# A change to a kernel

A Trainium2 kernel in Tile. Each change is traced through the code before it is run; then its result is given, and at the end why.

## The inputs

From the reference program:

~~~python
D_MODEL = 1024
BATCH = 1
SEQ = 1024
DEPTH = 2
DEC_BATCH = 1
DEC_SEQ = 32
PAST_LEN = 512
CHUNK = 64
HEAD_DIM = 64
H_A = 8
N_IDX_HEADS = 8
D_IDX = 64
TOPK_MAX = 256
T5_BUCKETS = 32
T5_MAX_DIST = 128
H_B = 8
DK_B = 64
DV_B = 64
CONV_B = 4
H_C = 8
DK_C = 32
DV_C = 64
H_D = 8
BAND_CHUNKS = 8
REL_CLIP = 128
D_FF = 2816
CONV_FF = 3
N_EVEN = (DEPTH + 1) // 2
N_ODD = DEPTH // 2
ALPHA = (2 * DEPTH) ** 0.25
BETA_INIT = (8 * DEPTH) ** -0.25
W_A = H_A * HEAD_DIM
W_B = H_B * DV_B
W_C = H_C * DV_C
W_D = H_D * HEAD_DIM
EVEN_SIZES = (W_A, W_A, W_A, N_IDX_HEADS * D_IDX, D_IDX, N_IDX_HEADS, 2 * H_B * DK_B + W_B, H_B, H_B, W_B)
ODD_SIZES = (H_C * DK_C, H_C * DK_C, W_C, H_C, H_C, W_C, 3 * W_D)
kernel_name = 'hybrid_dsa_gdn_mlstm_band_streaming_step'
~~~

The reference program's inputs, by name, type and shape:

~~~text
x_prompt: float32 [1, 1024, 1024]
x_sample: float32 [1, 32, 1024]
cache_a_k: float32 [1, 1, 512, 8, 64]
cache_a_v: float32 [1, 1, 512, 8, 64]
cache_a_kidx: float32 [1, 1, 512, 64]
state_b_s: float32 [1, 1, 8, 64, 64]
state_b_conv: float32 [1, 1, 3, 1536]
state_c_c: float32 [1, 1, 8, 32, 64]
state_c_n: float32 [1, 1, 8, 32]
state_c_m: float32 [1, 1, 8]
cache_d_k: float32 [1, 1, 512, 8, 64]
cache_d_v: float32 [1, 1, 512, 8, 64]
state_ffn_conv: float32 [2, 1, 2, 5632]
w_in_even: float32 [1, 1024, 4184]
w_out_even: float32 [1, 1024, 1024]
t5_bias: float32 [32, 8]
b_conv_w: float32 [1, 4, 1536]
b_a_log: float32 [1, 8]
b_dt_bias: float32 [1, 8]
b_norm_w: float32 [1, 64]
w_in_odd: float32 [1, 1024, 3088]
w_out_odd: float32 [1, 1024, 1024]
c_i_bias: float32 [1, 8]
c_f_bias: float32 [1, 8]
c_norm_w: float32 [1, 64]
d_rel_bias: float32 [1, 257, 8]
ln_mix_g: float32 [2, 1024]
ln_mix_b: float32 [2, 1024]
ln_ffn_g: float32 [2, 1024]
ln_ffn_b: float32 [2, 1024]
ffn_w_up: float32 [2, 1024, 5632]
ffn_conv_w: float32 [2, 3, 5632]
ffn_w_down: float32 [2, 2816, 1024]
~~~

## The kernel

This version passes the check below. Parts that the changes do not touch are left out, as marked.

~~~python
import numpy as np
from contextlib import ExitStack
import concourse.bass as bass
import concourse.tile as tile
from concourse import mybir
F32 = mybir.dt.float32
F32R = mybir.dt.float32r
I32 = mybir.dt.int32
BF16 = mybir.dt.bfloat16
U32 = mybir.dt.uint32
AF = mybir.ActivationFunctionType
ALU = mybir.AluOpType
AX = mybir.AxisListType
PSUM = bass.MemoryType.PSUM
T = 1056
GR = [(0, 384), (384, 384), (768, 288)]
TT = [(i * 128, 128) for i in range(8)] + [(1024, 32)]
GT = [(0, 1, 2), (3, 4, 5), (6, 7, 8)]
ALPHA = (2 * 2) ** 0.25
NF = 22
MT = 24 * T / 2.4
class Fill:
    def __init__(self, gen):
        self.gen, self.due, self.total = gen, 0.0, 0.0
    def run(self, ns):
        self.due += ns
        while self.due > 0 and self.gen:
            x = next(self.gen, None)
            if x is None:
                self.gen = None
                break
            self.due -= x
            self.total += x
def pipeline(units, depth, tick=lambda: None, gap=1):
    live = []
    units = iter(units)
    more = True
    since = gap
    while live or more:
        since += 1
        if more and len(live) < depth and (since > gap or not live):
            since = 1
            u = next(units, None)
            if u is None:
                more = False
            else:
                live.append(u)
        for u in live[::-1]:
            try:
                next(u)
# ... lines 51 to 56 stand in the diff
        nc = self.nc
        p = self.pool
        self.const = p("const", 1)
        self.wraw = p("wraw", 2)
        self.wsp = p("wsp", 3)
        self.tp = p("tp", 2)
        self.small = p("small", 2)
# ... lines 64 to 68 left out
        self.ident = self.const.tile([128, 128], F32, name="ident")
        nc.gpsimd.affine_select(self.ident, one, pattern=[[1, 128]], base=0, channel_multiplier=-1,
                                compare_op=ALU.is_equal, fill=0.0)
    def pool(self, name, bufs, space=bass.MemoryType.SB, es=None, side=None):
        return (es or self.es).enter_context(
            self.tc.tile_pool(name=name, bufs=bufs, space=space, side=side, reuse_waits="tile"))
    def split(self, hi, lo, src):
        self.nc.scalar.activation(hi, src, AF.Copy)
        self.nc.vector.tensor_tensor(lo, src, hi.bitcast(F32), op=ALU.subtract)
# ... lines 78 to 84 left out
        raw = self.wraw.tile([128, 1024], F32, name="wraw")
        nc.sync.dma_start(raw, ap)
        hi = self.wsp.tile([128, 1024], F32R, name="whi")
        lo = self.wsp.tile([128, 1024], F32R, name="wlo")
        self.split(hi, lo, raw)
        return hi, lo
    def t_tiles(self):
        return [[self.tp.tile([128, 2, 4, GR[g][1]], F32R, name=f"T{g}") for _ in range(2)] for g in range(3)]
    def dense(self, jobs, X, skew=0, hook=None):
# ... lines 94 to 139 left out
    def rsqrt(self, v, n, p, eps, mul=1.0):
        nc = self.nc
        sm = self.small
        a = sm.tile([128, n], F32, name=f"rsa{n}")
        y = sm.tile([128, n], F32, name=f"rsy{n}")
        t = sm.tile([128, n], F32, name=f"rst{n}")
        a, y, t = a[:p], y[:p], t[:p]
        nc.vector.tensor_scalar(a, v, mul, eps, op0=ALU.mult, op1=ALU.add)
        nc.vector.tensor_scalar(t.bitcast(I32), a.bitcast(I32), 1, None, op0=ALU.logical_shift_right)
        nc.vector.tensor_scalar(y.bitcast(I32), t.bitcast(I32), -1, 0x5f3759df, op0=ALU.mult, op1=ALU.add)
        nc.vector.tensor_scalar(a, a, -0.5, None, op0=ALU.mult)
        for _ in range(3):
            nc.vector.tensor_tensor(t, y, y, op=ALU.mult)
            nc.vector.tensor_tensor(t, t, a, op=ALU.mult)
            nc.vector.scalar_tensor_tensor(y, t, 1.5, y, op0=ALU.add, op1=ALU.mult)
        return y
    def ln_rows(self, r, p, gb):
# ... lines 157 to 162 left out
        rs = self.rsqrt(mv[:p, 1:2], 1, p, 1e-5)
        nc.vector.scalar_tensor_tensor(r[:p], r[:p], mv[:p, 0:1], gb[0][:p], op0=ALU.subtract, op1=ALU.mult)
        nc.vector.scalar_tensor_tensor(r[:p], r[:p], rs, gb[1][:p], op0=ALU.mult, op1=ALU.add)
    def ps(self):
        return self.pa.tile([128, 512], F32, name="pa")
# ... lines 168 to 180 left out
        nc, A = self.nc, self.A
# ... lines 182 to 271 left out
    def ev_copy(self, dst, scale=1.0, func=AF.Copy):
# ... lines 273 to 286 left out
                l = self.stage.tile([128, 384], F32R, name="sl")
# ... lines 288 to 296 left out
                l = self.stage.tile([128, 384], F32R, name="sl")
# ... lines 298 to 314 left out
    def att_cache(self, ck, D, j):
        nc = self.nc
        if True:
            for c in range(0, 512, 256):
                st = self.stage.tile([128, 384], F32, name="vst")
                h = self.stage.tile([128, 384], F32R, name="sh")
                l = self.stage.tile([128, 384], F32R, name="sl")
                nc.sync.dma_start(st[:, :256], ck[j, :, c:c + 256])
                self.split(h[:, :256], l[:, :256], st[:, :256])
                nc.sync.dma_start(D[1][0, j, :, 1024 + c:1280 + c], h[:, :256].bitcast(F32))
                nc.sync.dma_start(D[1][1, j, :, 1024 + c:1280 + c], l[:, :256].bitcast(F32))
    def odd_mlstm(self, X, D, e1, hook):
        nc, A = self.nc, self.A
# ... lines 328 to 375 left out
                F = gp.tile([8, T], F32, name="F")
# ... lines 377 to 497 left out
                sq = w2.tile([128, 8, 64], F32, name="sq")
# ... lines 499 to 521 left out
    def attend(self, D, vout, cv, tiles, bias, M):
# ... lines 523 to 541 left out
        def unit(h, t, k0, nk, nn, q, k, on, sm):
            j = h // 2
            r = slice(64 * (h % 2), 64 * (h % 2) + 64)
            t0, P = TT[t]
            nf = nk - nn
            cuts = [(c, min(512, nf - c)) for c in range(0, nf, 512)] + [(nf, nn)]
            s = ab.tile([128, 1024], F32, name="s", bufs=4)
            mx = self.small.tile([128, 4], F32, name="mx", bufs=4)
            for i, (c, n) in enumerate(cuts):
                p = self.ps()
                nc.tensor.matmul(p[:P, :n], q[:, t0:t0 + P], k[:, k0 + c:k0 + c + n], start=True, stop=False)
                nc.tensor.matmul(p[:P, :n], q[r, t0:t0 + P], KL[j][r, k0 + c:k0 + c + n], start=False, stop=True)
                nc.vector.tensor_tensor_reduce(
                    out=s[:P, c:c + n], in0=p[:P, :n], in1=bias(t, h, c if c < nf else None, n), scale=1.0,
                    scalar=mx[:P, i - 1:i] if i else 1e30, op0=ALU.add, op1=ALU.min, accum_out=mx[:P, i:i + 1])
            nc.scalar.activation(s[:P, :nk], s[:P, :nk], AF.Exp, bias=mx[:P, len(cuts) - 1:len(cuts)], scale=-1.0,
                                 accum_out=sm[:P, t, h % 2:h % 2 + 1])
            yield
            yield
            kt = [(c, min(128, nk - c)) for c in range(0, nk, 128)]
            pT = ab.tile([128, 8, 128], F32, name="pT")
            for b in range(0, len(kt), 4):
                p = self.ps()
                pv = p.rearrange("p (a q) -> p a q", q=128)
                nb = kt[b:b + 4]
                nfull = len([x for x in nb if x[1] == 128])
                for a, (c, n) in enumerate(nb):
                    nc.tensor.transpose(pv[:n, a, :P], s[:P, c:c + n], self.ident[:P, :P])
                if nfull:
                    self.copy(b % 8 == 4, pT[:, b:b + nfull, :P], pv[:, :nfull, :P])
                if nfull < len(nb):
                    n = nb[-1][1]
                    self.copy(b % 8 == 4, pT[:n, b + nfull, :P], pv[:n, nfull, :P])
            yield
            po = self.pmm.tile([128, 512], F32, name="mm")
            for i, (c, n) in enumerate(kt):
                nc.tensor.matmul(po[:P, 0:64], pT[:n, i, :P], V[j][:n, k0 // 128 + i, r],
                                 start=(i == 0), stop=(i == len(kt) - 1))
            self.copy(1, on[:P, t, h % 2], po[:P, 0:64])
        def units():
# ... lines 582 to 585 left out
                    on = ab.tile([128, 9, 2, 64], F32, name="on", bufs=1)
                    sm = self.small.tile([128, 9, 2], F32, name="sum")
# ... lines 588 to 597 left out
        def finish(j, on, sm):
# ... lines 599 to 604 left out
            for g in range(3):
                p = self.ps()
                o = 0
                for t in GT[g]:
                    P = TT[t][1]
# ... lines 610 to 614 left out
    def load_bias(self, es, name, far):
        nc, A = self.nc, self.A
# ... lines 617 to 619 left out
        H = {}
# ... lines 621 to 634 left out
    def band(self, D, M):
        nc, A = self.nc, self.A
        with ExitStack() as es:
# ... lines 638 to 644 left out
            def bias(t, h, c, n):
# ... lines 646 to 652 left out
    def out_proj(self, w, M, xsrc, l, rows, after):
        nc, A = self.nc, self.A
        for t, (t0, p) in enumerate(TT):
            nc.sync.dma_start(rows[t][:p], xsrc[t0:t0 + p])
        with ExitStack() as es:
# ... lines 658 to 662 left out
                raw = self.wraw.tile([128, 1024], F32, name="wraw")
# ... lines 664 to 668 left out
            for g in range(3):
                for t in GT[g]:
                    t0, p = TT[t]
                    o = t0 - GR[g][0]
                    for h in range(2):
# ... lines 674 to 681 left out
                        nc.vector.scalar_tensor_tensor(r, r, ALPHA, ps[:p], op0=ALU.mult, op1=ALU.add)
                    after(t, gb)
    def even(self, X, D, e1, hook):
        nc, A = self.nc, self.A
# ... lines 686 to 694 stand in the diff
            cp = self.pool("cv", 1, es=ce, side="right")
            cw = cp.tile([128, 12, 4], F32, name="cw")
            hi0 = cp.tile([128, 12, 3], F32, name="hi0")
            ho = cp.tile([128, 12, 6], F32, name="ho")
            nc.sync.dma_start(cw, A["b_cw"])
            nc.sync.dma_start(hi0, A["b_hist"])
            ie = ExitStack()
            ip = self.pool("ix", 1, es=ie, side="right")
            ge = ExitStack()
            gp = self.pool("ixg", 1, es=ge, side="right")
# ... lines 705 to 708 left out
            def ev0(g, ps):
                g0, n = GR[g]
                R = slice(96, 104)
# ... lines 712 to 722 left out
            def evq(j):
                def f(g, ps):
                    g0, n = GR[g]
                    for h in range(2):
                        r, o = slice(64 * h, 64 * h + 64), slice(64 - 64 * h, 128 - 64 * h)
                        q = qs[:, 2 * j + h, g0:g0 + n]
                        nc.scalar.activation(q[r], ps[r], AF.Copy, scale=0.125)
                        nc.vector.scalar_tensor_tensor(q[o], ps[r], 0.125, q[r].bitcast(F32),
                                                       op0=ALU.mult, op1=ALU.subtract)
                return f
# ... lines 733 to 738 stand in the diff
                        nc.gpsimd.tensor_copy(h[:, 1027:1030], hi0[:, m])
                    h = H[m]
                    if g < 2:
                        nc.scalar.activation(h[:, 3 + 384 * g:387 + 384 * g], ps, AF.Copy)
                        return
                    nc.scalar.activation(h[:, 771:1027], ps[:, :256], AF.Copy)
                    nc.scalar.activation(h[:, 1030:1062], ps[:, 256:288], AF.Copy)
                    nc.gpsimd.tensor_copy(ho[:, m, 0:3], h[:, 1024:1027])
                    nc.gpsimd.tensor_copy(ho[:, m, 3:6], h[:, 1059:1062])
                    c = cp.tile([128, 1059], F32, name="c")
                    nc.scalar.activation(c, h[:, 0:1059], AF.Copy, scale=cw[:, m, 0:1])
                    for j in (1, 2, 3):
                        nc.vector.scalar_tensor_tensor(c, h[:, j:j + 1059], cw[:, m, j:j + 1], c,
                                                       op0=ALU.mult, op1=ALU.add)
                    nc.scalar.activation(h[:, 0:1059], c, AF.Tanh, scale=0.5)
# ... lines 754 to 762 stand in the diff
                    st = self.stage.tile([128, 384], F32, name="vst")
                    nc.scalar.activation(st[:, :n], ps, AF.Tanh, scale=0.5)
                    nc.vector.scalar_tensor_tensor(Y["y"][:, j, g0:g0 + n], st[:, :n], 1.0, ps,
                                                   op0=ALU.add, op1=ALU.mult)
                return ev
            Y = {}
# ... lines 769 to 772 left out
            conv = len(jobs)
            jobs += [(W[17 + j], evz(j)) for j in range(4)]
            fill = Fill(self.dense(jobs, X, 2, hook))
            for c in range(0, 512, 256):
# ... lines 777 to 797 stand in the diff
        R = slice(96, 104)
        self.al = gp.tile([128, 2], F32, name="al")
        nc.sync.dma_start(self.al[R, 0:1], A["b_dt"])
        nc.sync.dma_start(self.al[R, 1:2], A["b_al"])
        nc.gpsimd.memset(S, 0.0)
    def gates(self, cp, gp, S, N, egl):
        nc, A = self.nc, self.A
        R = slice(96, 104)
# ... lines 806 to 814 left out
        nc.scalar.activation(e, e, AF.Exp, scale=-1.0)
        nc.scalar.activation(e, e, AF.Ln, bias=1.0)
# ... lines 817 to 821 left out
        last = gp.tile([128, 17], F32, name="last")
# ... lines 823 to 836 left out
        for t, (t0, P) in enumerate(TT):
            p = self.ps()
            nc.tensor.transpose(p[:P, 0:104], S[:, t0:t0 + P], self.ident[0:104, 0:104])
            nc.tensor.transpose(p[:P, 128:136], gc[R, t0:t0 + P], self.ident[R, R])
            nc.vector.tensor_copy(N[:P, t, 0:16], p[:P, 64:80])
            nc.vector.tensor_copy(N[:P, t, 16:24], p[:P, 128:136])
            nc.vector.tensor_copy(N[:P, t, 32:40], p[:P, 96:104])
        nc.vector.tensor_scalar(N[:, :, 0:8], N[:, :, 0:8], 8 ** -0.5, None, op0=ALU.mult)
# ... lines 845 to 850 stand in the diff
    def scores(self, ip, gp, qs, ki, N, fill):
        nc = self.nc
        sc = {}
        for t in self.SEL:
            nk = 544 if t == 8 else 128 * (t + 1)
            sc[t] = ip.tile([128, nk], F32, name=f"sc{t}"), nk
            if t == 8:
                nc.gpsimd.memset(sc[t][0], 0.0)
        def unit(t, c, n):
            s, nk = sc[t]
            t0, P = TT[t]
            o = c if t < 8 else (T + c if c < 512 else 1024)
            for h in range(8):
                r = slice(64 * (h % 2), 64 * (h % 2) + 64)
                p = self.ps()
                nc.tensor.matmul(p[:P, :n], qs[:, h, t0:t0 + P], ki[:, 0, o:o + n], start=True, stop=False)
                nc.tensor.matmul(p[:P, :n], qs[r, h, t0:t0 + P], ki[r, 1, o:o + n], start=False, stop=True)
                x = gp.tile([128, 512], F32, name="x", bufs=3)
                nc.scalar.activation(x[:P, :n], p[:P, :n], AF.Relu)
                w = N[:P, t, h:h + 1]
                if h == 0:
                    nc.vector.tensor_scalar(s[:P, c:c + n], x[:P, :n], w, 0.0, op0=ALU.mult, op1=ALU.add)
                else:
                    nc.vector.scalar_tensor_tensor(s[:P, c:c + n], x[:P, :n], w, s[:P, c:c + n],
                                                   op0=ALU.mult, op1=ALU.add)
                yield
            if t < 8 and c + n == nk:
                nc.vector.memset(s[0:64, nk - 64:nk], -3e38)
        pipeline((unit(t, c, min(512, sc[t][1] - c)) for t in self.SEL for c in range(0, sc[t][1], 512)), 2,
                 lambda: fill.run(700))
        return sc
# ... lines 882 to 888 stand in the diff
        thr = ip.tile([128, n], F32, name="thr")
        neg = ip.tile([128, n], F32, name="neg")
        cnt = ip.tile([128, n], F32, name="cnt")
        kc = ip.tile([128, n], F32, name="kc")
        k2 = ip.tile([128, n], F32, name="k2")
# ... lines 894 to 954 left out
        for i, t in enumerate(SEL):
            s, nk = sc[t]
            P = TT[t][1]
# ... lines 958 to 962 left out
            nc.vector.tensor_tensor_scan(cs, eq, eq, 0.0, op0=ALU.add, op1=ALU.max)
            nc.vector.scalar_tensor_tensor(eq, cs, cnt[:P, i:i + 1], eq, op0=ALU.is_le, op1=ALU.mult)
            nc.vector.scalar_tensor_tensor(eq, s[:P], th, eq, op0=ALU.is_gt, op1=ALU.add)
            nc.vector.tensor_scalar(mk, eq, 1.0, -1e30, op0=ALU.subtract, op1=ALU.mult)
            if t < 8:
# ... lines 968 to 977 stand in the diff
        cm = cp.tile([128, 4, 128], F32, name="cm")
        nc.sync.dma_start(cm, A["gmask"])
        nw = cp.tile([128, 1], F32, name="nw")
        nc.sync.dma_start(nw, A["b_nw"])
        nc.vector.tensor_scalar(nw, nw, 0.5, None, op0=ALU.mult)
        Ss = [cp.tile([128, 4, 128], F32, name=f"S{i}") for i in range(2)]
        nc.gpsimd.memset(Ss[0], 0.0)
# ... lines 985 to 1069 stand in the diff
                    p = self.ps()
                    pv = p.rearrange("p (h k t) -> p h k t", h=2, k=2)
                    for i in range(2):
                        h = 4 * b + 2 * i + a
# ... lines 1074 to 1144 stand in the diff
            for p_ in range(2 if t < 8 else 1):
                Lc = min(64, L)
                r = slice(64 * p_, 64 * p_ + Lc)
                ro = slice(64 - 64 * p_, 64 - 64 * p_ + Lc)
# ... lines 1149 to 1167 left out
                U = self.ps()
# ... lines 1169 to 1172 left out
                for a in range(2):
                    ra = slice(64 * a, 64 * a + 64)
                    nc.vector.tensor_tensor(S[ra, :, 64 * a:64 * a + 64], sd[ra],
                                            U[ra, 0:256].rearrange("p (j d) -> p j d", d=64), op=ALU.add)
                for h in range(8):
                    nc.tensor.matmul(W[ro, h * 64:h * 64 + 64], B[r, h, r], vn[r, h], start=False, stop=(h == 7),
# ... lines 1179 to 1187 stand in the diff
                nc.vector.memset(ms, 0.0)
            nc.vector.tensor_reduce(ms[rr], sq[rr], axis=AX.X, op=ALU.add)
            rs = self.rsqrt(ms, 8, 128, 1e-6, 1 / 64)
            nc.gpsimd.tensor_tensor(on[rr], on[rr], bc(rs[rr], 64), op=ALU.mult)
            yield
            p = self.ps()
            pv = p.rearrange("p (j t) -> p j t", t=128)
            for j in range(4):
                nc.tensor.transpose(pv[:, j, rr], on[rr, 2 * j:2 * j + 2], self.ident[rr, rr])
            for a in range(2 if t < 8 else 1):
# ... lines 1198 to 1204 stand in the diff
    def dsa(self, D, M):
        nc, A = self.nc, self.A
        with ExitStack() as es:
            bp, get = self.load_bias(es, "a", A["a_far"])
# ... lines 1209 to 1212 left out
            sel = bp.tile([128, o], BF16, name="sel")
# ... lines 1214 to 1225 left out
            def bias(t, h, c, n):
                P = TT[t][1]
# ... lines 1228 to 1245 left out
def prep(I):
    c = np.ascontiguousarray
    D = {}
# ... lines 1249 to 1289 left out
    D["b_dt"] = c(I["b_dt_bias"].reshape(8, 1))
    D["b_al"] = c(I["b_a_log"].reshape(8, 1))
    D["b_cw"] = c(I["b_conv_w"].reshape(4, 12, 128).transpose(2, 1, 0))
    D["b_hist"] = c(I["state_b_conv"].reshape(3, 12, 128).transpose(2, 1, 0))
    D["b_nw"] = c(np.tile(I["b_norm_w"].reshape(64, 1), (2, 1)))
    D["b_s0"] = c(I["state_b_s"].reshape(4, 128, 64).transpose(1, 0, 2))
# ... lines 1296 to 1308 stand in the diff
    def t5(rel):
        n = np.abs(rel)
        big = 8 + (np.log(np.maximum(n, 1).astype(np.float32) / 8).astype(np.float32)
                   / np.float32(np.log(16)) * 8).astype(np.int32)
        return np.where(rel > 0, 16, 0) + np.where(n < 8, n, np.minimum(big, 15))
# ... lines 1314 to 1317 left out
        D[n] = c(I[n])
    return D
def build(tc, A, layers=(0, 1), final=None):
    with ExitStack() as es:
        k = K(tc, A, es)
        nc = k.nc
        X = k.t_tiles()
        load_x(k, X)
        hook = None
        xres = A["x_n"]
# ... lines 1328 to 1334 stand in the diff
                else:
                    y = k.odd_mlstm(X, D, e1, hook)
                M = k.t_tiles()
                for i, (g0, n) in enumerate(GR):
# ... lines 1339 to 1344 left out
            with ExitStack() as e2:
                rp = k.pool("rows", 1, es=e2)
                rows = [rp.tile([128, 1024], F32, name=f"r{t}") for t in range(9)]
                def after(X, out):
                    def toT(g):
                        X[g] = [k.tp.tile([128, 2, 4, GR[g][1]], F32R, name=f"T{g}") for _ in range(2)]
                        k.rows_to_T(g, rows, X)
                    def f(t, gb):
                        t0, p = TT[t]
# ... lines 1354 to 1362 left out
                X = [None] * 3
# ... lines 1364 to 1373 left out
def finish(O):
# ... lines 1375 to 1380 left out
    ak, av, dk, dv, ki = kT(O["a_k_out"]), vN(O["a_v_out"]), kT(O["d_k_out"]), vN(O["d_v_out"]), O["a_ki_out"].T
    bs = O["b_s_out"].transpose(0, 2, 1, 3).reshape(2, 8, 64, 64)
    bc = O["b_conv_out"].reshape(128, 12, 2, 3).transpose(2, 3, 1, 0).reshape(2, 3, 1536)
    cc = O["c_c_out"].transpose(0, 2, 1, 3).reshape(2, 8, 32, 64)
    cn = O["c_n_out"].transpose(0, 2, 1, 3).reshape(2, 8, 32)
    cm = O["c_m_out"].T
# ... lines 1387 to 1398 left out
    D = prep({n: np.asarray(a) for n, a in inputs.items()})
    arrays, A = {}, {}
    for n, a in D.items():
        arrays[f"in_{n}_dram"] = a
        A[n] = nc.dram_tensor(f"in_{n}_dram", a.shape, mybir.dt.from_np(a.dtype), kind="ExternalInput").ap()
    for n, s in OUTS.items():
        A[n] = nc.dram_tensor(f"{n}_dram", s, F32, kind="ExternalOutput").ap()
# ... lines 1406 to 1409 left out
~~~

## The check

Each version is built for the chip and then run in the instruction-level simulator with its race detector on. The run must end, and the outputs must be finite and agree with the reference within bounds. A version can fail by a data race, a semaphore race, a deadlock, NaN or inf, wrong values, a read of memory that it has not written, or a refusal by the build. The simulator fills memory that was never written with NaN and refuses most reads of bytes that still belong to an earlier tile. Tile gives a tile its slot at its first write; tiles of one tag take their slots in the order in which the code first writes them, while other ready work may be reordered; a deadlock over slots is found when the kernel is built.

## Change 1, to the kernel above

~~~diff
--- before.py
+++ after.py
@@ -51,6 +51,22 @@
             except StopIteration:
                 live.remove(u)
             tick()
+def streams(*parts):
+    parts = [(iter(units), depth, []) for units, depth in parts]
+    more = True
+    while more:
+        more = False
+        for units, depth, live in parts:
+            if len(live) < depth:
+                u = next(units, None)
+                if u is not None:
+                    live.append(u)
+            for u in live[::-1]:
+                try:
+                    next(u)
+                except StopIteration:
+                    live.remove(u)
+            more = more or bool(live)
 class K:
     def __init__(self, tc, A, es):
         self.tc, self.nc, self.A, self.es = tc, tc.nc, A, es
@@ -686,9 +702,17 @@
         W = A["w_even"]
         if True:
             yp = self.pool("ev", 1, es=e1)
-            N = yp.tile([128, 9, 48], F32, name="N")
+            N = yp.tile([128, 9, 64], F32, name="N")
             egl = yp.tile([128, 4, 17], F32, name="egl")
+            SS = yp.tile([128, 9, 16], F32, name="SS")
+            nc.gpsimd.memset(SS, 1.0)
+            two = yp.tile([128, 2], F32, name="two")
+            nc.gpsimd.memset(two, 0.0)
+            for h in range(2):
+                nc.gpsimd.memset(two[64 * h:64 * h + 64, h:h + 1], 1.0)
             self.gcd = self.tc.dram_tile([8, T], F32, name="gcd")
+            self.gda = [self.tc.dram_tile([64 * 2064], F32, name=f"dA{i}") for i in range(9)]
+            self.gdz = self.tc.dram_tile([2, 9, 64, 256], F32, name="dZ")
             self.cvd = self.tc.dram_tile([12, 128, T], F32, name="cvd")
             self.msd = self.tc.dram_tile([9, 128, 1024], BF16, name="msd")
             ce = ExitStack()
@@ -733,6 +757,8 @@
             H = {}
             def evc(m):
                 def ev(g, ps):
+                    if g == 1 and m - 1 in H:
+                        sums(m - 1)
                     if g == 0:
                         h = H[m] = cp.tile([128, 1062], F32, name="h", bufs=2)
                         nc.gpsimd.memset(h[:, 0:3], 0.0)
@@ -754,9 +780,22 @@
                     nc.vector.scalar_tensor_tensor(c, h[:, 0:1059], 1.0, c, op0=ALU.add, op1=ALU.mult)
                     nc.sync.dma_start(self.cvd[m, :, 0:1024], c[:, 0:1024])
                     nc.sync.dma_start(self.cvd[m, :, 1024:T], c[:, 1027:1059])
+                    if m < 8:
+                        nc.scalar.activation(h[:, 0:1059], c, AF.Square)
+                    else:
+                        H.pop(m)
                     if m == 11:
                         nc.sync.dma_start(A["b_conv_out"], ho)
                 return ev
+            def sums(m):
+                h = H.pop(m)
+                p = self.ps()
+                for t, (t0, P) in enumerate(TT):
+                    o = t0 if t < 8 else 1027
+                    nc.tensor.matmul(p[:P, 2 * t:2 * t + 2], h[:, o:o + P], two, start=True, stop=True)
+                for pr, ts in ((slice(0, 128), slice(0, 8)), (slice(0, 32), slice(8, 9))):
+                    nc.vector.tensor_copy(SS[pr, ts, 2 * m:2 * m + 2],
+                                          p[pr, 2 * ts.start:2 * ts.stop].rearrange("p (t a) -> p t a", a=2))
             def evz(j):
                 def ev(g, ps):
                     g0, n = GR[g]
@@ -777,21 +816,26 @@
                 st = self.stage.tile([128, 384], F32, name="vst")
                 nc.sync.dma_start(st[:, :256], A["a_cki"][:, c:c + 256])
                 self.split(ki[:, 0, T + c:T + 256 + c], ki[:, 1, T + c:T + 256 + c], st[:, :256])
+            zero = gp.tile([128, 512], F32, name="x", bufs=3)
+            nc.gpsimd.memset(zero, 0.0)
+            for c in range(0, 1032, 344):
+                nc.sync.dma_start(self.gda[0].rearrange("(p c) -> p c", p=128)[:, c:c + 344], zero[:, :344])
             fill.run(first * MT + 1)
             sc = self.scores(ip, gp, qs, ki, N, fill)
             ge.close()
-            for j in range(4):
-                self.att_cache(A["a_ck"], D, j)
+            y = Y["y"] = self.pool("y", 1, es=e1).tile([128, 4, T], F32, name="y")
             with ExitStack() as te:
                 tp = self.pool("tk", 2, es=te, side="right")
-                for _ in self.topk(ip, tp, sc):
-                    fill.run(min(4000, conv * MT - fill.total - fill.due))
+                for i, _ in enumerate(self.topk(ip, tp, sc)):
+                    if i in (4, 8, 12, 16):
+                        self.att_cache(A["a_ck"], D, i // 4 - 1)
+                    fill.run(5000)
             ie.close()
-            y = Y["y"] = self.pool("y", 1, es=e1).tile([128, 4, T], F32, name="y")
             fill.run(1e9)
             ce.close()
+            self.stages.close()
             with ExitStack() as e2:
-                self.gdn(N, egl, y, e2, fill)
+                self.gdn(N, SS, egl, y, e2)
             return y
     def gates_init(self, gp, S):
         nc, A = self.nc, self.A
@@ -845,6 +889,8 @@
         nc.scalar.activation(N[:, :, 8:16], N[:, :, 8:16], AF.Tanh, scale=0.5)
         nc.vector.tensor_scalar(N[:, :, 8:16], N[:, :, 8:16], 0.5, 0.5, op0=ALU.mult, op1=ALU.add)
         nc.vector.tensor_scalar(N[:, :, 40:48], N[:, :, 8:16], -1.0, None, op0=ALU.mult)
+        nc.vector.tensor_scalar(N[:, :, 48:56], N[:, :, 8:16], 0.5, None, op0=ALU.mult)
+        nc.vector.tensor_scalar(N[:, :, 56:64], N[:, :, 16:24], -1.0, None, op0=ALU.mult)
         nc.scalar.activation(N[:, :, 24:32], N[:, :, 16:24], AF.Exp)
         nc.scalar.activation(N[:, :, 32:40], N[:, :, 32:40], AF.Exp)
     SEL = (8, 2, 3, 4, 5, 6, 7)
@@ -882,7 +928,7 @@
     def topk(self, ip, tp, sc):
         nc = self.nc
         SEL = self.SEL
-        SC = (6, 7)
+        SC = (5, 6, 7)
         n, nv = len(SEL), len(SEL) - len(SC)
         i32 = [ip.tile([128, n], I32, name=f"i{i}") for i in range(4)]
         pref, xr, m, xn = i32
@@ -968,10 +1014,9 @@
                 nc.vector.memset(mk[0:64, nk - 64:nk], 1e30)
             nc.sync.dma_start(self.msd[t, :P, :nk], mk)
             yield
-    def gdn(self, N, egl, y, es, fill):
+    def gdn(self, N, SS, egl, y, es):
         nc, A = self.nc, self.A
         tp = self.tp
-        b12 = [tp.tile([128, 24, 128], F32, name=f"T{g}") for g in (0, 1) for _ in range(2)]
         cp = self.pool("gc", 1, es=es)
         w2 = self.pool("gw", 2, es=es)
         w1 = self.pool("g1", 1, es=es)
@@ -985,85 +1030,67 @@
         nc.gpsimd.memset(Ss[1], 0.0)
         for h in range(2):
             nc.sync.dma_start(Ss[1][64 * h:64 * h + 64, :, 64 * h:64 * h + 64], A["b_s0"][64 * h:64 * h + 64])
-        T16 = [b12[i][:, 0:8] for i in range(2)]
-        R16 = [b12[i][:, 8:16] for i in range(2)]
-        for i in range(2):
-            nc.gpsimd.memset(b12[i][:, 0:16], 0.0)
-        x4s = [b12[2 + i][:, 0:8].rearrange("p (j a) t -> p j (a t)", a=2) for i in range(2)]
-        Bs = [b12[2 + i][:, 8:16] for i in range(2)]
-        Rs = [b12[2 + i][:, 16:24] for i in range(2)]
-        kqs = [b12[i][:, 16:24].rearrange("p (j a) t -> p j a t", a=2) for i in range(2)]
-        dA, dT, dR = [self.tc.dram_tile([9, 64, 16, 16], F32, name=n) for n in ("dA", "dT", "dR")]
-        eye = cp.tile([64, 16, 16], F32, name="eye")
-        nc.sync.dma_start(eye, A["eye16"])
-        done = []
+        b = [tp.tile([128, 3, 8, 128], F32, name=f"T{g}") for g in (0, 1) for _ in range(2)]
+        b += [tp.tile([128, 2, 8, 128], F32, name="T2") for _ in range(2)]
+        b = [x[:, i] for x in b for i in range(x.shape[1])]
+        b8 = cp.tile([128, 2, 8, 32], F32, name="b8")
+        Ds, Bs = b[:8] + [b8[:, 0]], b[8:] + [b8[:, 1]]
+        dA, dZ = self.gda, self.gdz
+        def full(x):
+            return x.rearrange("(h s) -> h s", h=8)[:, 0:16384].rearrange("h (p c) -> p h c", c=128)
+        def blocks(x):
+            return x.rearrange("(m s) -> m s", s=2064)[:, 0:2048].rearrange("m (i c) -> m i c", c=128)[:, :, 0:16]
+        F = self.wsp.tile([128, 8, 128], F32, name="whi").rearrange("p a b -> p (a b)")
+        nc.gpsimd.memset(F, 0.0)
+        F = F[:, 0:936].rearrange("p (t c) -> p t c", c=104)
+        f3 = cp.tile([128, 9, 8], F32, name="f3")
+        FT = cp.tile([128, T], F32, name="FT")
+        nc.gpsimd.memset(FT[96:128], 0.0)
+        sel = cp.tile([128, 4, 128], F32, name="sel")
+        nc.sync.dma_start(sel, A["sel"])
+        rs = self.rsqrt(SS.rearrange("p t h -> p (t h)"), 144, 128, 4e-6).rearrange("p (t h) -> p t h", h=16)
+        nc.vector.tensor_copy(F[:, :, 0:8], rs[:, :, 8:16])
+        nc.vector.tensor_scalar(F[:, :, 32:40], rs[:, :, 0:8], 0.125, None, op0=ALU.mult)
+        nc.vector.tensor_tensor(F[:, :, 64:72], rs[:, :, 8:16], N[:, :, 40:48], op=ALU.mult)
+        for a, b in ((64, 64), (32, 96)):
+            nc.vector.tensor_tensor(F[:, :, b:b + 8], F[:, :, a:a + 8], N[:, :, 24:32], op=ALU.mult)
+        nc.vector.tensor_tensor(f3, rs[:, :, 8:16], N[:, :, 32:40], op=ALU.mult)
+        for g in range(3):
+            p = self.ps()
+            for i, t in enumerate(GT[g]):
+                P = TT[t][1]
+                nc.tensor.transpose(p[0:104, i * 128:i * 128 + P], F[:P, t], self.ident[:P, :P])
+            nc.scalar.activation(FT[0:104, GR[g][0]:GR[g][0] + GR[g][1]], p[0:104, 0:GR[g][1]], AF.Copy)
+        done1, done2, done3, done4 = set(), set(), set(), set()
         def bc(ap, n):
             return ap[:, :, None].to_broadcast([ap.shape[0], ap.shape[1], n])
         def hd(ap):
             return ap.rearrange("p (h d) -> p h d", h=8)
-        def unit(u, t):
+        def factor(i, sl):
+            r = slice(32 * i, 32 * i + 32)
+            p = self.ps().rearrange("p (j t) -> p j t", t=128)
+            for j in range(4):
+                nc.tensor.matmul(p[:, j, :sl.stop - sl.start], sel[r, j], FT[r, sl], start=True, stop=True,
+                                 tile_position=(32 * i, 0))
+            return p
+        def products(u, t):
             t0, L = TT[t]
             sl = slice(t0, t0 + L)
-            B, x4, kq, R, Tn = Bs[u % 2], x4s[u % 2], kqs[u % 2], Rs[u % 2], T16[u % 2]
-            cv = w2.tile([128, 12, 128], F32, name="cv")
-            nc.sync.dma_start(cv[:, :, :L], self.cvd[:, :, sl].rearrange("m p t -> p m t"))
-            yield
-            qk = [w1.tile([128, 512], F32, name=f"nat{i}") for i in range(2)]
-            ss = w2.tile([128, 16], F32, name="ss")
-            bv = w2.tile([128, 8, 64], F32, name="bv")
-            kt = w2.tile([128, 8, 64], F32, name="kt")
-            for i in range(3):
-                p = self.ps()
-                for j in range(4):
-                    nc.tensor.transpose(p[:L, j * 128:j * 128 + 128], cv[:, 4 * i + j, :L], self.ident)
-                if i == 2:
-                    beta = N[:L, t, 8:16]
-                    nc.vector.tensor_tensor(bv[:L], hd(p[:L]), bc(beta, 64), op=ALU.mult)
-                else:
-                    nc.scalar.activation(qk[i][:L], p[:L], AF.Copy)
-                    sq = w1.tile([128, 8, 64], F32, name="sq")
-                    nc.scalar.activation(sq[:L], hd(p[:L]), AF.Square)
-                    nc.vector.tensor_reduce(ss[:L, 8 * i:8 * i + 8], sq[:L], axis=AX.X, op=ALU.add)
-                yield
-            nc.gpsimd.tensor_scalar(bv[:L], bv[:L], 0.5, None, op0=ALU.mult)
-            rs = self.rsqrt(ss[:L], 16, L, 4e-6)
-            yield
-            f = w2.tile([128, 4, 8], F32, name="f")
-            g = [N[:L, t, 8 * i:8 * i + 8] for i in range(5)]
-            nc.vector.tensor_scalar(f[:L, 0], rs[:, 0:8], 0.125, None, op0=ALU.mult)
-            nc.vector.tensor_tensor(f[:L, 1], f[:L, 0], g[3], op=ALU.mult)
-            nc.vector.scalar_tensor_tensor(f[:L, 2], rs[:, 8:16], -1.0, g[1], op0=ALU.mult, op1=ALU.mult)
-            nc.vector.tensor_tensor(f[:L, 2], f[:L, 2], g[3], op=ALU.mult)
-            nc.vector.tensor_tensor(f[:L, 3], rs[:, 8:16], g[4], op=ALU.mult)
-            nc.gpsimd.tensor_tensor(kt[:L], hd(qk[1][:L]), bc(f[:L, 3], 64), op=ALU.mult)
-            yield
-            nc.sync.dma_start(B[:L, :, :L], self.gcd[None, :, sl].broadcast_to([L, 8, L]))
-            D = w1.tile([128, 8, 128], F32, name="D", bufs=2)
-            nc.vector.tensor_tensor(B[:L, :, :L], B[:L, :, :L], bc(g[2], L), op=ALU.subtract)
-            nc.gpsimd.tensor_tensor(D[:L, :, :L], B[:L, :, :L], cm[:L, None, 0, :L].to_broadcast([L, 8, L]), op=ALU.add)
-            nc.gpsimd.tensor_tensor(B[:L, :, :L], B[:L, :, :L], cm[:L, None, 1, :L].to_broadcast([L, 8, L]), op=ALU.add)
+            D, B = Ds[t], Bs[t]
+            cv = self.wraw.tile([128, 8, 128], F32, name="wraw")
+            nc.sync.dma_start(cv[:, :, :L], self.cvd[0:8, :, sl].rearrange("m p t -> p m t"))
+            nc.sync.dma_start(D[:L, :, :L], self.gcd[None, :, sl].broadcast_to([L, 8, L]))
+            yield
+            kq = self.wsp.tile([128, 4, 2, 128], F32, name="whi")
+            for i, c in ((0, 4), (1, 0)):
+                nc.vector.tensor_tensor(kq[:, :, i, :L], cv[:, c:c + 4, :L], factor(i, sl)[:, :, :L], op=ALU.mult)
+            for h in range(8):
+                nc.scalar.activation(D[:L, h, :L], D[:L, h, :L], AF.Abs, bias=N[:L, t, 56 + h:57 + h])
+            yield
             nc.scalar.activation(D[:L, :, :L], D[:L, :, :L], AF.Exp, scale=-1.0)
-            nc.scalar.activation(B[:L, :, :L], B[:L, :, :L], AF.Exp)
-            if L < 128:
-                nc.gpsimd.memset(x4, 0.0)
-            for dst, i, fac in ((0, 1, rs[:, 8:16]), (1, 0, f[:L, 0]), (2, 1, f[:L, 2]), (3, 0, f[:L, 1])):
-                src = w2.tile([128, 512], F32, name="src")
-                nc.vector.tensor_tensor(hd(src[:L]), hd(qk[i][:L]), bc(fac, 64), op=ALU.mult)
-                yield
-                p = self.ps()
-                pv = p.rearrange("p (j t) -> p j t", t=128)
-                for j in range(4):
-                    nc.tensor.transpose(pv[:, j, :L], src[:L, j * 128:j * 128 + 128], self.ident[:L, :L])
-                if dst < 2:
-                    nc.scalar.activation(kq[:, :, dst, :L], pv[:, :, :L], AF.Copy)
-                elif L < 128:
-                    o = 0 if dst == 2 else 64
-                    nc.scalar.activation(x4[:, :, o:o + L], pv[:, :, :L], AF.Copy)
-                elif dst == 3:
-                    nc.scalar.activation(x4[:, :, 64:192], pv, AF.Copy)
-                else:
-                    nc.scalar.activation(x4[:, :, 0:64], pv[:, :, 0:64], AF.Copy)
-                    nc.scalar.activation(x4[:, :, 192:256], pv[:, :, 64:128], AF.Copy)
+            nc.gpsimd.tensor_tensor(B[:L, :, :L], D[:L, :, :L], cm[:L, None, 0, :L].to_broadcast([L, 8, L]), op=ALU.mult)
+            yield
+            nc.gpsimd.tensor_tensor(D[:L, :, :L], D[:L, :, :L], bc(N[:L, t, 40:48], L), op=ALU.mult)
             yield
             for a in range(2):
                 for b in range(2):
@@ -1074,71 +1101,128 @@
                         r = slice(64 * a, 64 * a + 64)
                         nc.tensor.matmul(pv[:L, i, :, :L], kq[r, h // 2, 0, :L], kq[r, h // 2, :, :L],
                                          start=True, stop=True)
-                    for i in range(2):
-                        h = 4 * b + 2 * i + a
-                        nc.vector.scalar_tensor_tensor(D[:L, h, :L], pv[:L, i, 0, :L], N[:L, t, 40 + h:41 + h],
-                                                       D[:L, h, :L], op0=ALU.mult, op1=ALU.mult)
                     hs = slice(4 * b + a, 4 * b + a + 3, 2)
+                    nc.vector.tensor_tensor(D[:L, hs, :L], D[:L, hs, :L], pv[:L, :, 0, :L], op=ALU.mult)
                     nc.vector.tensor_tensor(B[:L, hs, :L], B[:L, hs, :L], pv[:L, :, 1, :L], op=ALU.mult)
                     yield
-            nb = L // 16
-            dv = dA[t, 0:8 * nb].rearrange("(h b) i j -> b i h j", b=nb)
-            for b in range(nb):
-                r = slice(16 * b, 16 * b + 16)
-                nc.sync.dma_start(dv[b], D[r, :, r])
-            yield
-            Z = w1.tile([64, 16, 16], F32, name="Z")
-            Tz = w1.tile([64, 16, 16], F32, name="Tz")
-            Rz = w1.tile([64, 16, 16], F32, name="Rz")
-            m = 8 * nb
-            nc.sync.dma_start(Z[:m], dA[t, 0:m])
-            nc.gpsimd.tensor_copy(Tz[:m], eye[:m])
+            nc.sync.dma_start(full(dA[u])[:L, :, :L], D[:L, :, :L])
+            done1.add(u)
+        def substitution(us):
+            while not done1.issuperset(us):
+                yield
+            yield
+            n = (len(us) + 1) // 2
+            Z, Tz, Rz = [w1.tile([128, 3, 16, 16], F32, name=x)[:, :n] for x in ("Z", "Tz", "Rz")]
+            if len(us) % 2:
+                nc.gpsimd.memset(Z[64:128, n - 1], 0.0)
+            for i, u in enumerate(us):
+                nc.sync.dma_start(Z[64 * (i % 2):64 * (i % 2) + 64, i // 2], blocks(dA[u]))
+            nc.sync.dma_start(Tz, A["eye16"][:, None].broadcast_to([128, n, 16, 16]))
+            yield
+            yield
             for i in range(1, 16):
-                pr = w1.tile([64, 16, 16], F32, name="pr", bufs=2)
-                nc.vector.tensor_tensor(pr[:m, 0:i, 0:i], Tz[:m, 0:i, 0:i].rearrange("p j c -> p c j"),
-                                        Z[:m, i:i + 1, 0:i].to_broadcast([m, i, i]), op=ALU.mult)
-                nc.vector.tensor_reduce(Tz[:m, i, 0:i], pr[:m, 0:i, 0:i], axis=AX.X, op=ALU.add)
-                if i % 5 == 0:
+                pr = w1.tile([128, 3, 16, 16], F32, name="pr")
+                for k in range(n):
+                    nc.vector.tensor_tensor(pr[:, k, 0:i, 0:i], Tz[:, k, 0:i, 0:i].rearrange("p j c -> p c j"),
+                                            Z[:, k, i:i + 1, 0:i].to_broadcast([128, i, i]), op=ALU.mult)
+                nc.vector.tensor_reduce(Tz[:, :, i, 0:i], pr[:, :n, 0:i, 0:i], axis=AX.X, op=ALU.add)
+                if i % 3 == 0:
                     yield
-            nc.gpsimd.tensor_copy(Rz[:m], Tz[:m].rearrange("p i c -> p c i"))
-            nc.sync.dma_start(dT[t, 0:m], Tz[:m])
-            nc.sync.dma_start(dR[t, 0:m], Rz[:m])
-            for d, dst in ((dT, Tn), (dR, R16[u % 2])):
-                dv = d[t, 0:m].rearrange("(h b) i j -> b i h j", b=nb)
-                for b in range(nb):
-                    r = slice(16 * b, 16 * b + 16)
-                    nc.sync.dma_start(dst[r, :, r], dv[b])
-            yield
-            yield
+            nc.scalar.activation(Rz, Tz.rearrange("p n i c -> p n c i"), AF.Copy)
+            for i, z in enumerate((Tz, Rz)):
+                z = z.rearrange("p n i c -> p n (i c)")
+                m = len(us) // 2
+                nc.sync.dma_start(dZ[i, us[0]:us[0] + 2 * m].rearrange("(n s) m x -> (s m) n x", s=2), z[:, :m])
+                if len(us) % 2:
+                    nc.sync.dma_start(dZ[i, us[-1]], z[0:64, m])
+            done2.update(us)
+        def inverse(u, t):
+            while u not in done2:
+                yield
+            L = TT[t][1]
+            D = Ds[t]
+            c16 = w2.tile([128, 2, 8, 16], F32, name="c16")
+            for i in range(2):
+                nc.sync.dma_start(c16[:, i], dZ[i, u].rearrange("(h b) (i j) -> (b i) h j", b=8, j=16))
+            am = w2.tile([128, 2, 4, 128], F32, name="am")
             levels = (0, 1) if L == 128 else (0,)
-            T32, Rl = Tn, R16[u % 2]
+            def cut(l, q):
+                nc.gpsimd.tensor_tensor(am[:L, q, :, :L], D[:L, 4 * q:4 * q + 4, :L],
+                                        cm[:L, None, 1 + l, :L].to_broadcast([L, 4, L]), op=ALU.mult)
+            cut(0, 0)
+            cut(0, 1)
+            yield
+            yield
+            Tl, Rl = [self.wsp.tile([128, 8, 128], F32, name="wlo") for i in range(2)]
+            for i, x in enumerate((Tl, Rl)):
+                nc.gpsimd.tensor_tensor(x[:L, :, :L].rearrange("p h (b j) -> p h b j", j=16),
+                                        c16[:L, i, :, None].to_broadcast([L, 8, L // 16, 16]),
+                                        cm[:L, None, 3, :L].rearrange("p x (b j) -> p x b j", j=16)
+                                        .to_broadcast([L, 8, L // 16, 16]), op=ALU.mult)
+            yield
             for l in levels:
                 last = l == levels[-1]
-                Tl, T32 = T32, w1.tile([128, 8, 128], F32, name="T32")
+                R = D if last else w1.tile([128, 8, 128], F32, name="R32")
+                T32 = None if last else w1.tile([128, 8, 128], F32, name="T32")
+                Y = w2.tile([128, 2, 4, 128], F32, name="Y", bufs=1)
+                for q in range(2):
+                    p = self.ps().rearrange("p (h t) -> p h t", t=128)
+                    for h in range(4):
+                        nc.tensor.matmul(p[:L, h, :L], am[:L, q, h, :L], Rl[:L, 4 * q + h, :L], start=True, stop=True)
+                    nc.scalar.activation(Y[:L, q, :, :L], p[:L, :, :L], AF.Copy)
+                    yield
+                if not last:
+                    cut(1, 0)
+                    cut(1, 1)
                 for q in range(2):
                     hq = slice(4 * q, 4 * q + 4)
-                    am = w2.tile([128, 4, 128], F32, name="am")
-                    Y = w2.tile([128, 4, 128], F32, name="Y")
-                    nc.gpsimd.tensor_tensor(am[:L, :, :L], D[:L, hq, :L],
-                                            cm[:L, None, 2 + l, :L].to_broadcast([L, 4, L]), op=ALU.mult)
-                    yield
                     p = self.ps().rearrange("p (h t) -> p h t", t=128)
                     for h in range(4):
-                        nc.tensor.matmul(p[:L, h, :L], am[:L, h, :L], Rl[:L, 4 * q + h, :L], start=True, stop=True)
-                    nc.scalar.activation(Y[:L, :, :L], p[:L, :, :L], AF.Copy)
-                    yield
-                    p = self.ps().rearrange("p (h t) -> p h t", t=128)
-                    for h in range(4):
-                        nc.tensor.matmul(p[:L, h, :L], Tl[:L, 4 * q + h, :L], Y[:L, h, :L], start=True, stop=True)
+                        nc.tensor.matmul(p[:L, h, :L], Tl[:L, 4 * q + h, :L], Y[:L, q, h, :L], start=True, stop=True)
                     nc.vector.tensor_tensor(R[:L, hq, :L], Rl[:L, hq, :L], p[:L, :, :L], op=ALU.add)
                     if not last:
                         p = self.ps().rearrange("p (h t) -> p h t", t=128)
                         for h in range(4):
-                            nc.tensor.matmul(p[:L, h, :L], Y[:L, h, :L], Tl[:L, 4 * q + h, :L], start=True, stop=True)
+                            nc.tensor.matmul(p[:L, h, :L], Y[:L, q, h, :L], Tl[:L, 4 * q + h, :L], start=True, stop=True)
                         nc.vector.tensor_tensor(T32[:L, hq, :L], Tl[:L, hq, :L], p[:L, :, :L], op=ALU.add)
-                Rl = R
-            yield
-            while len(done) < u:
+                    yield
+                Rl, Tl = R, T32
+            done3.add(u)
+        def unit(u, t):
+            t0, L = TT[t]
+            sl = slice(t0, t0 + L)
+            R, B = Ds[t], Bs[t]
+            while u not in done2:
+                yield
+            cv = w1.tile([128, 12, 128], F32, name="cv")
+            nc.sync.dma_start(cv[:, :, :L], self.cvd[:, :, sl].rearrange("m p t -> p m t"))
+            x4 = w2.tile([128, 4, 256], F32, name="x4")
+            bv = w2.tile([128, 8, 64], F32, name="bv")
+            kt = w2.tile([128, 8, 64], F32, name="kt")
+            if L < 128:
+                nc.gpsimd.memset(x4, 0.0)
+            yield
+            yield
+            def natural(i):
+                p = self.ps()
+                for j in range(4):
+                    nc.tensor.transpose(p[:L, j * 128:j * 128 + 128], cv[:, i + j, :L], self.ident)
+                return hd(p[:L])
+            nc.vector.tensor_tensor(kt[:L], natural(4), bc(f3[:L, t], 64), op=ALU.mult)
+            yield
+            nc.vector.tensor_tensor(bv[:L], natural(8), bc(N[:L, t, 48:56], 64), op=ALU.mult)
+            yield
+            p = factor(2, sl)
+            if L < 128:
+                nc.vector.tensor_tensor(x4[:, :, 0:L], cv[:, 4:8, :L], p[:, :, :L], op=ALU.mult)
+            else:
+                nc.vector.tensor_tensor(x4.rearrange("p j (a t) -> p j a t", t=64)[:, :, 0:4:3],
+                                        cv[:, 4:8].rearrange("p j (a t) -> p j a t", t=64),
+                                        p.rearrange("p j (a t) -> p j a t", t=64), op=ALU.mult)
+            yield
+            nc.vector.tensor_tensor(x4[:, :, 64:64 + L], cv[:, 0:4, :L], factor(3, sl)[:, :, :L], op=ALU.mult)
+            yield
+            while u not in done3 or len(done4) < u:
                 yield
             S = Ss[t // 8]
             on = w2.tile([128, 8, 64], F32, name="on")
@@ -1179,9 +1263,9 @@
                                      skip_group_check=True)
                 nc.scalar.activation(on[ro], hd(W[ro]), AF.Copy)
                 yield
-            done.append(u)
+            done4.add(u)
             rr = slice(0, 128) if t < 8 else slice(64, 64 + L)
-            sq = w1.tile([128, 8, 64], F32, name="sq")
+            sq = self.wsp.tile([128, 8, 128], F32, name="whi")[:, :, 0:64]
             nc.scalar.activation(sq[rr], on[rr], AF.Square)
             ms = w2.tile([128, 8], F32, name="ms")
             if t == 8:
@@ -1198,7 +1282,11 @@
                 s1 = slice(t0 + 64 * a, t0 + 64 * a + min(64, L))
                 ro = slice(64 - 64 * a, 64 - 64 * a + min(64, L))
                 nc.vector.scalar_tensor_tensor(y[:, :, s1], y[:, :, s1], nw, pv[:, :, ro], op0=ALU.mult, op1=ALU.mult)
-        pipeline((unit(u, t) for u, t in enumerate((8, 0, 1, 2, 3, 4, 5, 6, 7))), 2, lambda: None, 16)
+        U = (8, 0, 1, 2, 3, 4, 5, 6, 7)
+        streams(((products(u, t) for u, t in enumerate(U)), 2),
+                ((substitution(us) for us in ((0, 1, 2, 3), (4, 5, 6, 7, 8))), 1),
+                ((inverse(u, t) for u, t in enumerate(U)), 1),
+                ((unit(u, t) for u, t in enumerate(U)), 2))
         for i in range(2):
             for h in range(2):
                 nc.sync.dma_start(A["b_s_out"][i, 64 * h:64 * h + 64], Ss[i][64 * h:64 * h + 64, :, 64 * h:64 * h + 64])
@@ -1296,13 +1384,17 @@
     r, q = np.arange(128)[:, None], np.arange(128)[None]
     gm = np.zeros((128, 4, 128), np.float32)
     same = r // 64 == q // 64
-    gm[:, 0] = np.where(same & (q < r), 0, 1e30)
-    gm[:, 1] = np.where(same & (r <= q), 0, -1e30)
+    gm[:, 0] = same & (r <= q)
     for l in range(2):
         b = 16 * 2 ** l
-        gm[:, 2 + l] = (r // (2 * b) == q // (2 * b)) & (r % (2 * b) >= b) & (q % (2 * b) < b)
-    D["eye16"] = c(np.tile(np.eye(16, dtype=np.float32)[None], (64, 1, 1)))
+        gm[:, 1 + l] = (r // (2 * b) == q // (2 * b)) & (r % (2 * b) >= b) & (q % (2 * b) < b)
+    gm[:, 3] = r // 16 == q // 16
+    D["eye16"] = c(np.tile(np.eye(16, dtype=np.float32)[None], (128, 1, 1)))
     D["gmask"] = gm
+    sel = np.zeros((4, 32, 4, 2, 64), np.float32)
+    for h in range(8):
+        sel[:, h, h // 2, h % 2] = 1
+    D["sel"] = sel.reshape(128, 4, 128)
     D["a_cki"] = c(np.tile(I["cache_a_kidx"].reshape(512, 64).T, (2, 1)))
     D["a_ck"] = c(I["cache_a_k"].reshape(512, 4, 128).transpose(1, 2, 0))
     D["a_cv"] = c(I["cache_a_v"].reshape(4, 128, 4, 128).transpose(2, 1, 0, 3))
@@ -1328,7 +1420,8 @@
         for l in layers:
             last = l == layers[-1]
             with ExitStack() as e1:
-                k.stage = k.pool("stage", 2, es=e1)
+                k.stages = e1.enter_context(ExitStack())
+                k.stage = k.pool("stage", 2, es=k.stages, side="right")
                 D = k.att_drams(l)
                 if l == 0:
                     y = k.even(X, D, e1, hook)
~~~

### Trace

1. Diff hunks in order.
 - `streams` added: several round-robin generator groups, newest live generator first.
 - `even`: N widens to 64 columns; `SS`, `two`, DRAM tiles `gda` (9) and `gdz` are new.
 - `evc`/`sums`: squares left in `h`, summed by matmul into a `pa` PSUM tile, copied to `SS`.
 - `zero` (tag x) fills `gda[0]`; `y` is opened before `topk`; `att_cache` moves into the topk loop; `stages` closes before `gdn`.
 - `gates`: N columns 48:64. `topk`: `SC=(5,6,7)`.
 - `gdn`: T0/T1/T2 tiles recut, F/FT/sel factors, then `products`, `substitution`, `inverse`, `unit` with tags wraw, whi, wlo, Z, Tz, Rz, pr, c16, am, Y, R32, T32, cv, x4, bv, kt, pa.
 - `prep`: gmask, eye16, sel. `build`: the stage pool moves to the right side.

2. `sums`. Is `h` still alive and squared when it is read? For m=0, `ev` at g==2 writes Square into `h[:, 0:1059]`; m=1 at g==1 calls `sums(0)`. Tag h has 2 bufs; m=2 first writes at g==0, after `sums(0)`. m=7 is summed at m=8, g==1; m=8..11 are popped. Columns: t=8 reads 1027:1059, 32 wide, the same range stored to `cvd`. `SS` columns 2m, 2m+1 cover 16, and `gpsimd.memset(SS, 1.0)` covers rows 32:128 of t=8. The body of `dense` is left out; in plain group order this closes. Each `start=True` clears bits, not data, as the Trainium skill's PSUM page states, so nine results in one bank survive.

3. DRAM layout of `gda`. Size 64*2064 = 132096 = 8*16512. `full` writes h*16512 + p*128 + c. `blocks` reads m*2064 + i*128 + c with m = 8h+b; 8*2064 = 16512 and 2064 = 16*128+16, so it lands on (16b+i, 16b+c). The last one is 7*2064+15*128+15 = 16383, inside 16384. For u=0 (t=8, L=32) only 32x32 is written; the fill of 3*344 = 1032 columns by 128 partitions covers all of `gda[0]`, so no unwritten read occurs. u=1..8 write 128x128. Closed.

4. `substitution`. us=(0,1,2,3): n=2; Z[64*(i%2).., i//2] holds u=2k+s. Store: `"(n s) m x -> (s m) n x"` has s stride 16384 = 64*256, which merges. us=(4..8): n=3, upper half of k=2 is memset, m=2, and `dZ[i, 8]` comes from z[0:64, 2]. Step i reads Z[i,0:i] and T[0:i,0:i], all written by eye or earlier steps. Correct.

5. `inverse`. c16 reads all of `dZ[i,u]` and masks with cm[3]. Is D overwritten too early as `R = D`? `cut(1,·)` is issued in level 0, before the level-1 write; for L=32 both `cut(0,·)` come earlier still. wlo has 3 bufs, two tiles per inverse, one inverse live. Y has one buffer; its second tile is written after the first one's last reader. Closed.

6. Factors. F rows 0, 32, 64, 96 hold k, 0.125 q, -beta·k·exp, q·exp; FT 104:128 is zeroed first. `sel[r, j]` with `tile_position=(32 * i, 0)` uses row starts 0/32/64/96, legal by the Trainium skill's TensorE page, and each call has its own PSUM bank, so different row tiles do not share one. Vector reads one PSUM operand each time. D = exp(-|gc_c - gc_l|), bounded; masks cut the rest. T2 recut is 2048 elements inside 2304.

7. `products` slots. wraw: 2 bufs, at most 2 live products. whi: 3 bufs, two kq plus one sq that is written and read with no yield between. Program order frees each before a fourth. Closed.

8. `unit` slots. `w1 = self.pool("g1", 1)` and `cv = w1.tile([128, 12, 128], F32, name="cv")`: one slot, while units run at depth 2. Can two units hold cv at once? Run `streams` by hand. Round 1: unit 0 enters and yields on `while u not in done2`. Round 2: unit 1 enters and yields likewise. Both stay there, because `substitution` needs products 0..3 before `done2.update(us)`, which adds 0, 1, 2, 3 together.

9. Call that round R. The substitution part runs before the unit part, so both units leave their loop in R. `for u in live[::-1]` runs unit 1 first: it issues the DMA into cv1. Then unit 0 issues the DMA into cv0. Code order of first writes for tag cv: cv1, cv0. cv0 gets the slot only after the last reader of cv1. Unit 1's readers are natural(4) in R+2, natural(8) in R+3, the factor-2 product in R+4 and the factor-3 product in R+5.

10. Does anything tie those readers to unit 0? PSUM tag pa: in R+2 unit 1 takes p1a (transposes of cv1), then unit 0 takes p0a, whose first write is `nc.tensor.transpose(p[:L, ...], cv[:, i + j, :L], ...)` from cv0. In R+3 unit 1 takes p1b for natural(8). Tiles of one tag are first written in code order, so p1b comes after p0a. p0a needs cv0 loaded; cv0 needs cv1 released; cv1 is released after the natural(8) transposes, which write p1b. The cycle is p1b → p0a → cv0 → cv1 release → p1b. More pa slots do not break it, since the order rather than the slot count binds. Reordering other ready work does not help either.

11. Is there an escape through the yields? Both units pass the same two yields after the cv DMA, with no test between them, so they stay in step until `while u not in done3 or len(done4) < u`, which follows all cv reads. The old code had cv in `w2` with two slots and a start gap of 16; both are gone. The suspicion stands.

12. Remaining: right-side pools close in the order ixg, tk, ix, cv, stage, which is last-in first-out. `att_cache` calls at i = 4, 8, 12, 16 need 17 yields from `topk`; those lines are left out. N columns 48:64 are derived from columns already used over the full range.

13. Forecast: arithmetic, layouts and initialised bytes hold up. The one fault found is the single cv slot claimed by unit 1 before unit 0, tied back through the order of pa tiles. It is fixed by the code order and so should appear on every schedule, as a slot deadlock at build.

Verdict before the run: it deadlocks (chance of passing: 22 in 100).

### Result

The version deadlocked.

~~~text
DeadlockException: Deadlock detected!
Tile sum_8703 (needed by I-8704, InstMemset from kernel.py::604) is waiting for a slot of tag 'sum' (without tag= or offset=, a tile's tag is its name) of pool 'small' (bufs=2); all of that tag's slots are held by sum_7632, sum_8140.
Tile cv_5490 (needed by I-5491, InstDMACopy from kernel.py::1198) is waiting for a slot of tag 'cv' (without tag= or offset=, a tile's tag is its name) of pool 'g1' (bufs=1); all of that tag's slots are held by cv_5485.
Tile am_5917 (needed by I-5918, InstTensorTensor from kernel.py::1150) is waiting for a slot of tag 'am' (without tag= or offset=, a tile's tag is its name) of pool 'gw' (bufs=2); all of that tag's slots are held by am_5482, am_5677.
Tile wraw_9904 (needed by I-9905, InstDMACopy from kernel.py::102) is waiting for a slot of tag 'wraw' (without tag= or offset=, a tile's tag is its name) of pool 'wraw' (bufs=2); all of that tag's slots are held by wraw_5500, wraw_5717.
Tile wlo_5722 (needed by I-5724, InstTensorTensor from kernel.py::1158) is waiting for a slot of tag 'wlo' (without tag= or offset=, a tile's tag is its name) of pool 'wsp' (bufs=3); all of that tag's slots are held by wlo_5524, wlo_5525, wlo_5721.
Tile c16_6204 (needed by I-6205, InstDMACopy from kernel.py::1146) is waiting for a slot of tag 'c16' (without tag= or offset=, a tile's tag is its name) of pool 'gw' (bufs=2); all of that tag's slots are held by c16_5674, c16_5914.
If the tiles on a line above must be live at the same time, raise bufs= for their tag or give some of them another tag.
  line 1499, in kernel: with tile.TileContext(nc) as tc:
~~~

## Trying a fix

Steps 8 to 10 found this fault. The message's cv_5485 is the tile of unit 1, holding the only slot of tag `cv` in pool `g1`; cv_5490 is unit 0's. The waits on am, wlo, c16, wraw and sum are likely downstream. A repair can keep unit order; a gate needs no extra space.

~~~diff
--- before.py
+++ after.py
@@ -1063,4 +1063,5 @@
             nc.scalar.activation(FT[0:104, GR[g][0]:GR[g][0] + GR[g][1]], p[0:104, 0:GR[g][1]], AF.Copy)
         done1, done2, done3, done4 = set(), set(), set(), set()
+        cvread = set()
         def bc(ap, n):
             return ap[:, :, None].to_broadcast([ap.shape[0], ap.shape[1], n])
@@ -1193,5 +1194,5 @@
             sl = slice(t0, t0 + L)
             R, B = Ds[t], Bs[t]
-            while u not in done2:
+            while u not in done2 or len(cvread) < u:
                 yield
             cv = w1.tile([128, 12, 128], F32, name="cv")
@@ -1222,4 +1223,5 @@
             yield
             nc.vector.tensor_tensor(x4[:, :, 64:64 + L], cv[:, 0:4, :L], factor(3, sl)[:, :, :L], op=ALU.mult)
+            cvread.add(u)
             yield
             while u not in done3 or len(done4) < u:
~~~

Unit u now writes its cv only after every reader of the preceding unit's cv stands earlier in the code, so the slot and the pa order no longer oppose each other. The gate cannot stall the generators: unit 0 passes on done2 alone, and each unit adds itself before it waits on done3 and done4. No bytes are added. The remaining risk is a fault in left-out lines, or a space total or race that the deadlock hid. Chance of passing: 82 in 100.

The patched version passed the check.

The passing run confirms that ordering the units' `cv` tiles removes the deadlock, and shows no fault behind it; the `pa` leg was not tested alone, and the patched version was not run on a chip. The patch cures the fault. It gives up only letting the next unit enter its preparation before the previous unit's last `cv` read, with `cv` left at one slot. A second `cv` slot is another place to mend, at 6144 bytes per partition; it was not run, and nothing printed shows that it fits.

## Why change 1 failed

The rule that decides comes from the check's text: tiles of one tag are first written in the order in which the code writes them. A one-slot tag is therefore safe only when all reads of the earlier tile can be issued without anything that waits for the later one. Before the change, two `cv` slots and the wide start gap between units kept that so.

On a chip. The build stops while the instructions are being ordered, so no program exists and nothing reaches a chip.

The trace in hindsight. Steps 8 to 10 decided it, and they hold: one slot, both units released together with unit 1 first, then the tie back through `pa`. Recounted, the readers fall in rounds R+2 to R+5 as step 9 says. The `pa` leg follows from the printed code and the check's rule on first writes; the message does not name it. Step 2 rested on the left-out body of `dense` and step 12 on left-out lines of `topk`. The passing run of the patched version, which leaves both unchanged, shows no fault there.

To carry over. When interleaved generators run newest first and share a one-slot tag, check whether two can be released in the same round, and whether the first holder's reads need a later tile of another tag that the waiting one must write first.
